# A change to a kernel

A Trainium2 kernel in Tile. Each change is traced through the code before it is run; then its result is given, and at the end why.

## The inputs

From the reference program:

~~~python
D_MODEL = 1024
BATCH = 1
SEQ = 2048
DEPTH = 1
N_META = 16
D_MIX = D_MODEL
GLA_HEADS = 4
GLA_DK = D_MIX // 4 // GLA_HEADS
GLA_DV = D_MIX // 2 // GLA_HEADS
GLA_RANK = 16
GLA_TAU = 16.0
GLA_CHUNK = 64
GLA_PAD = GLA_CHUNK - N_META
SWA_HEADS = 8
SWA_KV_HEADS = 2
SWA_GROUP = SWA_HEADS // SWA_KV_HEADS
SWA_HD = D_MIX // 2 // SWA_HEADS
SWA_WINDOW = 128
SWA_BLOCK = 128
ROPE_DIM = SWA_HD // 4
ROPE_THETA = 500000.0
D_FF = 4 * D_MODEL
EPS = 1e-5
IN_SIZES = (GLA_HEADS * GLA_DK,
            GLA_HEADS * GLA_DK,
            GLA_HEADS * GLA_DV,
            GLA_HEADS * GLA_DV,
            GLA_RANK,
            SWA_HEADS * SWA_HD,
            SWA_KV_HEADS * SWA_HD,
            SWA_KV_HEADS * SWA_HD)
D_IN = sum(IN_SIZES)
kernel_name = "hybrid_gla_swa_sink_meta_layer"
_drawn_inputs = setup_inputs
def setup_inputs(seed: int = 0) -> dict:
    key = jax.random.key(seed)
    ks = jax.random.split(key, 14)
    f32 = jnp.float32
    nrm = lambda k, shape, s: jax.random.normal(k, shape, f32) * s
    return {
        "x": nrm(ks[0], (BATCH, SEQ, D_MODEL), 1.0),
        "meta_tokens": nrm(ks[1], (N_META, D_MODEL), 1.0),
        "norm_mix_w": 1.0 + nrm(ks[2], (DEPTH, D_MODEL), 0.02),
        "w_in": nrm(ks[3], (DEPTH, D_MODEL, D_IN), D_MODEL ** -0.5),
        "w_gate_up": nrm(ks[4], (DEPTH, GLA_RANK, GLA_HEADS * GLA_DK), GLA_RANK ** -0.5),
        "b_gate": nrm(ks[5], (DEPTH, GLA_HEADS * GLA_DK), 0.1),
        "gla_norm_w": 1.0 + nrm(ks[6], (DEPTH, GLA_DV), 0.02),
        "sinks": nrm(ks[7], (DEPTH, SWA_HEADS), 1.0),
        "w_out": nrm(ks[8], (DEPTH, D_MIX, D_MODEL), D_MIX ** -0.5),
        "norm_ff_w": 1.0 + nrm(ks[9], (DEPTH, D_MODEL), 0.02),
        "w_ff1": nrm(ks[10], (DEPTH, D_MODEL, D_FF), D_MODEL ** -0.5),
        "w_ff2": nrm(ks[11], (DEPTH, D_FF, D_MODEL), D_FF ** -0.5),
        "final_norm_w": 1.0 + nrm(ks[12], (D_MODEL,), 0.02),
    }
def setup_inputs(seed=0):
    import zlib
    import numpy as np
    out = dict(_drawn_inputs(seed))
    spreads = {}
    factors = {'norm_mix_w': 3.112,
     'b_gate': 2.82,
     'gla_norm_w': 6.356,
     'sinks': 64.0,
     'norm_ff_w': 10.108,
     'final_norm_w': 8.265}
    for name, (base, spread) in spreads.items():
        noise = np.random.default_rng([zlib.crc32(name.encode()), seed]).standard_normal(out[name].shape)
        drawn = base * np.exp(spread * noise) if base else spread * noise
        out[name] = __import__('jax').numpy.asarray(drawn.astype(out[name].dtype))
    for name, factor in factors.items():
        out[name] = (out[name] * factor).astype(out[name].dtype)
    return out
~~~

## The kernel

This version passes the check below. Parts that the changes do not touch are left out, as marked.

~~~python
import contextlib
import numpy as np
import concourse.bass as bass
import concourse.tile as tile
from concourse import mybir
F32 = mybir.dt.float32
F32R = mybir.dt.float32r
U8 = mybir.dt.uint8
U32 = mybir.dt.uint32
AF = mybir.ActivationFunctionType
ALU = mybir.AluOpType
PSUM = bass.MemoryType.PSUM
DRAM = bass.MemoryType.DRAM
P = 128
D = 1024
L = 2048
KT = 8
# ... lines 18 to 27 left out
PLAIN = 32 - JOINT
GROUPS = [list(range(0, 8))] + ([list(range(8, PLAIN))] if PLAIN > 8 else [])
# ... lines 30 to 35 left out
class Layer:
# ... lines 37 to 51 left out
        for _ in range(n):
# ... lines 53 to 65 left out
    def rsqrt(self, pool, src, n, scale, out, parts=P):
# ... lines 67 to 69 left out
        nc.scalar.activation(y, src, AF.Ln, bias=self.eps[:parts], scale=scale)
# ... lines 71 to 74 left out
    def sumsq_add(self, src, acc, kt, n=NB, parts=P, fast=False):
        nc = self.nc
        if kt == 0:
            nc.scalar.activation(acc, src, AF.Square)
            return
        s = self.np_.tile([P, NB], F32, name="sq", tag="sq", bufs=3)[:parts, :n]
        nc.scalar.activation(s, src, AF.Square)
        (nc.vector if fast else nc.gpsimd).tensor_tensor(acc, acc, s, ALU.add)
    def rstd_bc(self, acc, n=NB, last=None):
        nc = self.nc
        ps = self.px.tile([P, NB], F32, name="psn", tag="sx")[:, :n]
        nc.tensor.matmul(ps, lhsT=self.ones, rhs=acc, start=True, stop=last is None)
        if last is not None:
            nc.tensor.matmul(ps, lhsT=self.ones, rhs=last, start=False, stop=True)
        return self.rsqrt_of(ps, n)
# ... lines 90 to 97 left out
        for j, acc in enumerate(accs):
            nc.tensor.matmul(ps[:, j : j + 1], lhsT=acc, rhs=self.ones[:, :1], start=True, stop=True)
        self.rsqrt(self.np_, ps, m, 1.0 / D, out, parts=n)
    def split_w(self, src, n=1024, key=None):
        nc, wp = self.nc, self.wp
        raw = wp.tile([P, 1024], F32, name="raw", tag="raw")[:, :n]
# ... lines 104 to 107 left out
        wh = wp.tile([P, 1024], F32R, name="wh", tag="wh")[:, :n]
        wl = wp.tile([P, 1024], F32R, name="wl", tag="wl")[:, :n]
        if key in self.low_at:
            nc.sync.dma_start(out=wl.bitcast(F32), in_=self.lows[self.low_at[key], :, :n])
        nc.scalar.activation(wh, raw, AF.Copy)
        if key not in self.low_at:
            nc.vector.tensor_tensor(wl, raw, wh.bitcast(F32), ALU.subtract)
            if key:
                at = self.low_at[key] = len(self.low_at)
                nc.sync.dma_start(out=self.lows[at, :, :n], in_=wl.bitcast(F32))
        return wh, wl
    def unit(self, name, dt=F32R, pool=None):
        pool = pool or self.ap_
        return pool.tile([P, 1024], dt, name=name, tag=pool.name)
    def pair(self, name, dt=F32R, pool=None):
        t = self.unit(name, dt, pool)
        return t[:, :NB], t[:, NB:]
    def halves(self, name, dt, keep=None):
        rest = []
        def half():
            if not rest:
                t = self.unit(name, dt)
                if keep is not None:
                    keep.append(t)
                rest.extend((t[:, :NB], t[:, NB:]))
            return rest.pop(0)
# ... lines 134 to 137 left out
        nc.scalar.activation(h, src, AF.Copy, scale=w)
        nc.vector.scalar_tensor_tensor(l, src, w, h.bitcast(F32), ALU.mult, ALU.subtract)
    def mm3(self, ps, wh, wl, ah, al, first, last, skip=False):
# ... lines 141 to 144 left out
    def product(self, w, act, nk=KT, k0=0, n=NB, pool=None):
        wh, wl = w
# ... lines 147 to 154 left out
    def meta_prep(self, cp):
# ... lines 156 to 160 left out
        nc.sync.dma_start(out=xm[:, :KT, :], in_=self.a["meta"])
        self.macc = cp.tile([P, NM], F32, name="macc", tag="macc")
        self.um = []
        for kt in range(KT):
# ... lines 165 to 167 left out
            self.sumsq_add(xm[:, kt, :], self.macc, kt, NM)
            self.um.append(t)
        self.umd = []
        for kt in range(KT // 2):
            t = self.mp.tile([P, 48], F32R, name=f"umd{kt}", tag=f"umd{kt}")
            nc.vector.tensor_scalar(t, self.ones[:, :48], 0.0, None, ALU.mult)
            lo, d = xm[:, KT + kt, :], xm[:, 2 * KT + kt, :]
            nc.vector.tensor_scalar(lo, xm[:, kt, :], self.nmix[:, kt : kt + 1], None, ALU.mult)
            k2 = kt + KT // 2
# ... lines 177 to 179 left out
            self.umd.append(t)
    def meta_norm(self, cp):
        nc = self.nc
        self.rbm = cp.tile([P, NM], F32, name="rbm", tag="rbm")
        nc.vector.tensor_copy(self.rbm, self.rstd_bc(self.macc, NM))
        self.rtm = cp.tile([NM, 1], F32, name="rtm", tag="rtm")
        self.rstd_tok([self.macc], NM, self.rtm)
    def rope(self, sp, raw, out, cs, n):
        nc = self.nc
        sw = sp.tile([P, NB], F32, name="sw", tag="sw", bufs=1)[:, :n]
        nc.vector.stream_shuffle(sw, raw, [q ^ 8 for q in range(32)])
        nc.vector.tensor_tensor(sw, sw, cs[:, 1, :], ALU.mult)
        nc.vector.tensor_tensor(out, raw, cs[:, 0, :], ALU.mult)
        nc.vector.tensor_tensor(out, out, sw, ALU.add)
    def in_prep(self, blk, between=()):
        nc, a = self.nc, self.a
        acc = self.np_.tile([P, NB], F32, name="acc", tag="acc", bufs=2)
        row = []
        for kt in range(0, KT, 2):
            x = self.xp.tile([P, 1024], F32, name="x", tag="x")
            nc.sync.dma_start(out=x, in_=a["x"][blk, :, kt : kt + 2, :].rearrange("p k c -> p (k c)"))
            for k in range(2):
# ... lines 202 to 204 left out
                self.sumsq_add(xk, acc, kt + k, fast=blk > 0 or kt + k > 5)
                row.append(hl)
# ... lines 207 to 209 left out
    def meta_features(self, f, w, sp):
        nc = self.nc
        ps = self.pd.tile([P, NB], F32, name="psd", tag="d")[:, :48]
        for kt in range(KT):
            wh, wl = w(kt)
            nc.tensor.matmul(ps, lhsT=wh, rhs=self.um[kt], start=kt == 0, stop=False)
            nc.tensor.matmul(ps, lhsT=wl, rhs=self.um[kt], start=False, stop=kt == KT - 1)
# ... lines 217 to 224 left out
        st = sp.tile([P, NB], F32, name="st", tag="st", bufs=3)
# ... lines 226 to 251 left out
    def first_proj(self, sp, wp, pp):
# ... lines 253 to 255 left out
        pss = [[pool.tile([P, NB], F32, name="psd", tag=tag) for _ in feats] for pool, tag in ((self.pd, "d"), (pp, "e"))]
        def load_x(nb, kp):
            t = xs[nb, kp] = wp.tile([P, 1024], F32, name="x", tag="x", bufs=5)
# ... lines 259 to 262 left out
        def load_w(k0, k1):
            n = (k1 - k0) * 384
            t = wp.tile([P, 768], F32, name="raw", tag="w0", bufs=4)
            nc.sync.dma_start(out=t[:, :n], in_=a["w0"][:, k0:k1].rearrange("p k c -> p (k c)"))
            return t[:, :n]
        def split_w(t, k):
            n = t.shape[1]
            h = wp.tile([P, 768], F32R, name="wh", tag="h0", bufs=5)[:, :n]
            l = wp.tile([P, 768], F32R, name="wl", tag="l0", bufs=5)[:, :n]
            nc.scalar.activation(h, t, AF.Copy)
            nc.vector.tensor_tensor(l, t, h.bitcast(F32), ALU.subtract)
            for i in range(n // 384):
                ws.append([(h[:, c], l[:, c]) for c in (slice(i * 384 + f * P, i * 384 + (f + 1) * P) for f in range(3))])
        def split_x(nb, kp, k):
# ... lines 277 to 280 left out
            u[nb].append(hl)
        def squares(nb, kp):
            if kp == 0:
                accs.append(self.np_.tile([P, NB], F32, name="acc", tag="acc", bufs=2))
            for k in range(2):
                self.sumsq_add(xs[nb, kp][:, k * NB : (k + 1) * NB], accs[nb], 2 * kp + k, fast=True)
        def matmuls(nb, k):
            for i in range(3):
                self.mm3(pss[nb][i], *ws[k][i], *u[nb][k], k == 0, k == KT - 1, True)
        raw = {}
        t, src = load_x(0, 0)
        for k in range(2):
            nc.sync.dma_start(out=t[:, k * NB : (k + 1) * NB], in_=src[:, k, :])
            raw[k] = load_w(k, k + 1)
        for k in range(2):
            split_w(raw[k], k)
            split_x(0, 0, k)
            matmuls(0, k)
        for kp in range(1, 4):
            load_x(0, kp)
            raw[kp] = load_w(2 * kp, 2 * kp + 2)
            split_w(raw[kp], 2 * kp)
# ... lines 303 to 307 left out
        for kp in range(4):
# ... lines 309 to 313 left out
            if kp == 0:
                self.more_consts()
                rb.append(self.rstd_bc(accs[0]))
# ... lines 317 to 319 left out
        def rest(nxt):
            next(nxt)
            rb.append(self.rstd_bc(accs[1]))
# ... lines 323 to 331 left out
            for _ in nxt:
# ... lines 333 to 335 left out
    def in_proj(self, hf, sp, pools=None):
        nc, a = self.nc, self.a
        u, rb, accs, cs = [], [], [], []
        def prep(nb, between=()):
            row, acc = self.in_prep(2 * hf + nb, between)
            u.append(row)
            accs.append(acc)
# ... lines 343 to 364 left out
        def values(ch):
            ws = []
            for k0, k1 in ((0, 3), (3, 6), (6, 8)):
                ws.append(self.split_w(a["wv"][ch, :, k0:k1, :].rearrange("p k c -> p (k c)"), (k1 - k0) * VH))
            for j0 in range(0, 8, 2):
                pss = [self.pd.tile([P, NB], F32, name="psd", tag="d")[:, :VH] for _ in range(2)]
                for k0, k1 in ((0, 3), (3, 6), (6, 8)):
                    for j, ps in zip((j0, j0 + 1), pss):
                        c = slice((j % 4) * P, (j % 4 + 1) * P)
                        for kt in range(k0, k1):
# ... lines 375 to 378 left out
                            nc.tensor.matmul(ps, lhsT=al, rhs=wh, start=False, stop=kt == KT - 1)
# ... lines 380 to 382 left out
                    st = sp.tile([P, NB], F32, name="st", tag="st", bufs=3)[:, :VH]
# ... lines 384 to 399 left out
        else:
            ws = [weights(first[0])]
            prep(0, [lambda f=f: ws.append(weights(f)) for f in first[1:]])
            pss = []
            for i, f in enumerate(first):
                pss.append((yield from self.product(ws[i], lambda k: u[0][k])))
                if i == 1:
                    rb.append(self.rstd_bc(accs[0]))
# ... lines 408 to 411 left out
            for i, f in enumerate(first):
                ps = yield from self.product(ws[i], lambda k: u[1][k])
                if i == 0:
                    rb.append(self.rstd_bc(accs[1]))
# ... lines 416 to 439 left out
    def quarters(self, u, rt, sp, cover):
# ... lines 441 to 454 left out
        def split(v, n, src):
            h, l = (tw.tile([P, 1024], F32R, name="t", tag="tw") for _ in range(2))
# ... lines 457 to 478 left out
        b.append(tokens(1, [(sp, "cs", 2), (self.wp, "raw", 3), (self.wp, "raw", 3), (sp, "cs", 2)]))
# ... lines 480 to 487 left out
        for _ in cover:
            pass
        later = [lambda f=f, v=v: f(v) for f in (rest(7, "12"), fourth, rest(5, "11")) for v in range(2)]
        self.value_quarters(q, ws, ops, rt, sp, later)
        self.have_v = 8
        return ops
    def value_weights(self, q, names):
        nc, vw, wv = self.nc, self.vw, self.a["wv"]
        for name in names:
            if name == "22":
                q[name] = [self.wp.tile([P, 1024], F32, name="w22", tag="raw")[:, : 2 * VH] for _ in range(2)]
# ... lines 499 to 506 left out
    def split_half(self, src):
        nc = self.nc
        wh, wl = (self.wp.tile([P, 1024], F32R, name=n, tag=n)[:, : 2 * VH] for n in ("wh", "wl"))
# ... lines 510 to 512 left out
    def value_quarters(self, q, ws, ops, rt, sp, later):
# ... lines 514 to 579 left out
            st = sp.tile([P, NB], F32, name="st", tag="st", bufs=3)[:, :VH]
# ... lines 581 to 586 left out
        at = 2
# ... lines 588 to 597 left out
        for i in range(2):
# ... lines 599 to 604 left out
            later.pop(0)()
        for j0 in (0, 2):
# ... lines 607 to 612 left out
            later.pop(0)()
# ... lines 614 to 617 left out
        pm.append(spare(48))
        meta_out(0, pm[0])
        for n, p in ((4, 6), (6, 7), (8, 4)):
            for i in range(2):
                ahead(n + i + 3)
                if later:
                    later.pop(0)()
# ... lines 625 to 636 left out
        for n, p in ((10, 5), (12, 3)):
            if p == 3:
                self.pair_0 = self.pair_load(F_SK, F_SQ + 1)
                self.split_pair(self.pair_0["w"], self.pair_0["r0"], (1, 2))
# ... lines 641 to 653 left out
    def split_pair(self, w, src, names):
        nc = self.nc
        wh = self.wp.tile([P, 1024], F32R, name="wh", tag="wh")
        wl = self.wp.tile([P, 1024], F32R, name="wl", tag="wl")
# ... lines 658 to 663 left out
    def pair_load(self, f0, f1, tags=(None, None)):
        o = {"f0": f0, "w": {}}
        for i, (f, tag) in enumerate(zip((f0, f1), tags)):
            t = o[f"r{i}"] = self.lent(tag) if tag else self.wp.tile([P, 1024], F32, name="r", tag="raw")
            self.nc.sync.dma_start(out=t, in_=self.a["wf"][f].rearrange("p k c -> p (k c)"))
        return o
    def feature_quarters(self, pairs, ops, sp, evac, tables):
# ... lines 671 to 683 left out
        def sums_a(o):
            o["x"] = self.wp.tile([P, 1024], F32, name="x", tag="raw")
            TT(o["x"][:, up], o["r0"][:, lo], o["r1"][:, lo], ALU.subtract)
            TT(o["r1"][:, lo], o["r1"][:, lo], o["r1"][:, up], ALU.add)
        def sums_b(o):
            TT(o["x"][:, lo], o["r1"][:, lo], o["r0"][:, lo], ALU.subtract)
# ... lines 690 to 698 left out
        for j, (f0, f1) in enumerate(pairs):
            o, nxt = nxt, None
            w, r0, r1, x = o["w"], o["r0"], o["r1"], o["x"]
# ... lines 702 to 711 left out
            TT(r0[:, up], r0[:, up], x[:, lo], ALU.subtract)
# ... lines 713 to 715 left out
            else:
                h, l = (self.np_.tile([P, NB], F32R, name="s4", tag="acc", bufs=2) for _ in range(2))
            nc.scalar.activation(h, r0[:, up], AF.Copy)
            TT(u2, s, b1, ALU.add)
            product(o, b0, 2, False)
            TT(l, r0[:, up], h.bitcast(F32), ALU.subtract)
# ... lines 722 to 731 left out
            if nxt:
                self.split_pair(nxt["w"], nxt["r0"], (1, 2))
# ... lines 734 to 810 left out
    def swa(self, sp):
# ... lines 812 to 820 left out
        for _ in range(START):
# ... lines 822 to 827 left out
        for b in range(nblk):
# ... lines 829 to 837 left out
            blocks.append(self.swa_block(b, sp, qs, [vc] if b == 0 else [prev, vd], prepare if b + 1 < nblk else None))
            prev = vc
            for _ in range(PACE):
# ... lines 841 to 845 left out
    def swa_block(self, b, sp, qs, lhs, prepare):
# ... lines 847 to 851 left out
        for kv in range(2):
            pk.append((yield from self.swa_scores(kv, sp, qs, win, mask)))
# ... lines 854 to 861 left out
        ts.append(self.swa_transposes(sp, pk[1][0], b > 0))
# ... lines 863 to 879 left out
        st = sp.tile([P, 8, 4], F32, name="sst", tag="sst", bufs=2)
# ... lines 881 to 990 left out
        at, n = 0, 512
# ... lines 992 to 1030 left out
    def gla(self, gp):
# ... lines 1032 to 1035 left out
        wh = gp.tile([P, 256], F32R, name="wgh", tag="kT", bufs=1)
# ... lines 1037 to 1053 left out
        for _ in gates:
# ... lines 1055 to 1081 left out
        for _ in outs:
# ... lines 1083 to 1091 left out
    def gla_front(self, gp, lr):
# ... lines 1093 to 1097 left out
        for _ in gates:
# ... lines 1099 to 1213 left out
        st = gp.tile([P, 2, 4], F32, name="gst", tag="gst")
# ... lines 1215 to 1253 left out
    def load_mix(self, blks, mx, pool=None):
        nc = self.nc
        for i, blk in enumerate(blks):
            self.need_mix(4 * blk + 4)
            mx.append([])
            for kt in range(0, KT, 2):
                t = self.wp.tile([P, 1024], F32, name="mx", tag="raw")
                nc.sync.dma_start(out=t, in_=self.mix[blk, :, kt : kt + 2, :].rearrange("p k c -> p (k c)"))
                yield
                for k in range(2):
# ... lines 1264 to 1267 left out
                    mx[i].append((h, l))
# ... lines 1269 to 1272 left out
    def out_proj(self, blk, mx, halloc, acc, after=None, ws=()):
        nc, a = self.nc, self.a
        hs = []
        for m in range(KT):
            w = ws[m] if m < len(ws) else self.split_w(a["wo"][m].rearrange("p k c -> p (k c)"), key=("wo", m))
# ... lines 1278 to 1281 left out
            self.sumsq_add(h, acc, m, fast=True)
            hs.append(h)
# ... lines 1284 to 1288 left out
        return self.np_.tile([P, NB], F32, name="acc", tag="acc", bufs=2)
    def trunk(self, blk, ahead_of, hid_unit, last):
        nc, a = self.nc, self.a
        ahead, mx = self.ahead or self.start_mix([blk])
        for _ in ahead:
            pass
        self.ahead = None
        acc = self.acc_tile()
# ... lines 1297 to 1301 left out
        for m in range(KT):
            f.append(self.pair("f"))
# ... lines 1304 to 1306 left out
        def up(ff):
            w = self.split_w(a["w1"][ff].rearrange("p k c -> p (k c)"), key=("w1", ff))
            ps = yield from self.product(w, lambda k: f[k])
            if not rb:
                rb.append(self.rstd_bc(acc))
                self.rms.append(rb[0])
# ... lines 1313 to 1328 left out
        def down(g):
            group = groups[g]
            for m in range(KT):
# ... lines 1332 to 1334 left out
                if g == len(groups) - 1:
                    if m % 2:
                        nc.sync.dma_start(out=self.hpart[blk, :, m - 1 : m + 1, :], in_=two(units[m // 2]))
                    if not last and m >= 2:
                        self.ahead = self.ahead or ahead_of()
                        for _ in range(2 if len(group) < 8 else 3):
# ... lines 1341 to 1353 left out
    def outputs(self, blk, tiles):
        nc = self.nc
        acc = self.acc_tile()
        for m in range(KT):
            self.sumsq_add(tiles[m], acc, m, fast=True)
            if m % 2:
                yield
        rf = self.rstd_bc(acc)
        yield
        for m in range(KT + 1):
            if m < KT:
                h = tiles[m]
                nc.vector.scalar_tensor_tensor(h, h, self.nfin[:, m : m + 1], rf, ALU.mult, ALU.mult)
            if m:
# ... lines 1368 to 1377 stand in the diff
        at = 0
        while at < len(group):
            k = group[at] % 8
            n = min(8 - k, len(group) - at)
            src = self.a["w2"][group[at] // 8, m, :, k : k + n, :].rearrange("p k c -> p (k c)")
            self.nc.sync.dma_start(out=t[:, at * P : (at + n) * P], in_=src)
            at += n
    def held_units(self, hid, pools):
        for pool in pools:
            u = self.unit("hid", F32R, pool)
            self.nc.sync.dma_start(out=u.bitcast(F32), in_=self.held[len(hid)])
            hid.append((u[:, :NB], u[:, NB:]))
    def stage(self, blks, ax, hb, pq, spots):
# ... lines 1391 to 1393 left out
        st = dict(blks=blks, ax=ax, hb=hb, pq=pq, ops=ops, hu=hu, rb=[])
        def op_hi(n, src):
            h, l = self.unit("oh", F32R, spots[n].pop(0)), self.unit("ol", F32R, spots[n].pop(0))
            nc.scalar.activation(h, src, AF.Copy)
            for c in (slice(0, NB), slice(NB, 1024)):
                ops[n].append((h[:, c], l[:, c]))
# ... lines 1400 to 1402 left out
        st.update(op_hi=op_hi, normed=normed)
        return st
    def joint_pair(self, blks, ax, hb, pq):
        nc, a = self.nc, self.a
        spots = {1: [ax] * 4, 2: [ax] * 4, 6: [None] * 4, 5: [None] * 4, 7: [hb] * 4, 4: [hb] + [None] * 3, 3: [ax] * 4}
        st = self.stage(blks, ax, hb, pq, spots)
        st.update(tail=False, rb=self.rms, t1=[None, None])
# ... lines 1410 to 1412 left out
        def load(j):
            for u in range(4):
                t = self.unit("hu", F32, ax)
                nc.sync.dma_start(out=two(t), in_=self.hmid[blks[j], :, 2 * u : 2 * u + 2, :])
                hu[j].append(t)
# ... lines 1418 to 1427 left out
        def prefetch():
# ... lines 1429 to 1445 left out
            for _ in mix:
                yield
            self.cov_load(st, 0)
            self.cov_load(st, 1)
# ... lines 1450 to 1452 left out
    def joint_run(self, st):
        nc = self.nc
        for _ in self.prefetch:
            pass
        self.cov_split(st, 0)
        st["hid"], st["units"], st["acc"] = st["mx"][0], [], self.acc_tile()
        for u in range(4):
            t = self.unit("h", F32)
            nc.sync.dma_start(out=two(t), in_=self.a["x"][2, :, 2 * u : 2 * u + 2, :])
            st["units"].append(t)
        st["hs"] = [st["units"][m // 2][:, (m % 2) * NB : (m % 2 + 1) * NB] for m in range(KT)]
        with self.tc.manual_schedule():
            self.ordered(st)
    def cov_load(self, st, m):
        nc = self.nc
        raw = self.wp.tile([P, 1024], F32, name="raw", tag="raw")
        wl = self.wp.tile([P, 1024], F32R, name="wl", tag="wl")
        if st["tail"]:
            self.w2_load(raw, GROUPS[0], m)
        else:
            nc.sync.dma_start(out=raw, in_=self.a["wo"][m].rearrange("p k c -> p (k c)"))
        nc.sync.dma_start(out=wl.bitcast(F32), in_=self.lows[self.low_at[("w2", 0, m) if st["tail"] else ("wo", m)]])
        st.setdefault("cov_raw", {})[m] = raw, wl
    def cov_split(self, st, m):
        raw, wl = st["cov_raw"].pop(m)
        wh = self.wp.tile([P, 1024], F32R, name="wh", tag="wh")
        self.nc.scalar.activation(wh, raw, AF.Copy)
        st.setdefault("cov_w", {})[m] = wh, wl
    def tail_pair(self, blks, ax, hb, pq):
        nc, a = self.nc, self.a
        spots = {1: [ax] * 4, 2: [ax] * 4, 6: [ax] * 4, 5: [hb] * 4, 7: [ax] * 4, 4: [hb] + [None] * 3, 3: [None] * 4}
        st = self.stage(blks, ax, hb, pq, spots)
        st.update(tail=True, t1=[ax, ax], hs=self.left[0], rb=[self.rb2], hid=[])
        ahead, mx = self.ahead
        self.ahead = None
        acc = st["acc"] = self.acc_tile()
        hu, normed, op_hi = st["hu"], st["normed"], st["op_hi"]
        for u in range(4):
            t = self.unit("hu", F32)
            nc.sync.dma_start(out=two(t), in_=self.hres[0, :, 2 * u : 2 * u + 2, :])
            hu[0].append(t)
        def scale(m, h):
            nc.scalar.activation(h, h, AF.Copy, scale=self.nff[:, m : m + 1])
        done = []
        def after(m, h):
            nc.sync.dma_start(out=self.hres[1, :, m, :], in_=h)
            done.append((m, h))
            if m:
# ... lines 1501 to 1507 stand in the diff
                    scale(k, hu[0][k // 2][:, (k % 2) * NB : (k % 2 + 1) * NB])
            if m in (4, 5):
                normed(hu[0][2 * m - 8], 0)
                normed(hu[0][2 * m - 7], 0)
            if m in (6, 7):
                op_hi(m - 5, hu[0][2 * m - 12])()
# ... lines 1514 to 1523 stand in the diff
        for _ in self.finish:
            pass
        self.cov_split(st, 0)
        with self.tc.manual_schedule():
            self.ordered(st)
    def ordered(self, st):
        nc, a = self.nc, self.a
        tail, blks, ax, hb, pq = (st[n] for n in ("tail", "blks", "ax", "hb", "pq"))
        hu, rb, ops, op_hi, normed = (st[n] for n in ("hu", "rb", "ops", "op_hi", "normed"))
        hs1, hid3, w_hi = st["hs"], st["hid"], self.w_hi
        nj, j0, full = (16, 0, 14) if tail else (JOINT // 2, PLAIN // 2, JOINT // 2)
        hops = self.hops if tail else self.hops_j
        lo_half, up_half = slice(0, NB), slice(NB, 1024)
        TT = nc.vector.tensor_tensor
        W = {}
        def raw_tile(name):
            return self.wp.tile([P, 1024], F32, name=name, tag="raw")
        def w_load(j, i):
            t = W.setdefault(j, {})[f"r{i}"] = raw_tile("r")
            nc.sync.dma_start(out=t, in_=a["w1"][2 * (j0 + j) + i].rearrange("p k c -> p (k c)"))
# ... lines 1544 to 1559 stand in the diff
            W[j][5], W[j][4] = halves_of(w)
        def sum_d(j):
            r0 = W[j]["r0"]
            TT(r0[:, up_half], r0[:, up_half], W[j]["x"][:, lo_half], ALU.subtract)
        def hi_d(j):
            src = W[j]["r0"][:, up_half]
            h, l = self.pair("s4")
            nc.scalar.activation(h, src, AF.Copy)
            W[j][3] = h, l
            W[j]["lo_d"] = lambda: TT(l, src, h.bitcast(F32), ALU.subtract)
        lows = {}
        def hi(n, u, src):
            lows[n, u] = op_hi(n, src)
        b11, b21, b12, b22 = hu[0][:2], hu[0][2:], hu[1][:2], hu[1][2:]
        t1 = [None, None]
        def sum_1(u):
            t1[u] = self.unit("t1", F32, st["t1"][u])
# ... lines 1577 to 1582 left out
        def sum_4(u):
            TT(b21[u], b21[u], b11[u], ALU.subtract)
        add_up = lambda: (sums(0), sum_d(0))
        now = 0
        if not tail:
            chain = [
                (1.23, 0, lambda: sum_1(0)),
                (1.23, 0, lambda: sum_2(0)),
                (1.23, 0, lambda: sum_1(1)),
                (1.23, 0, lambda: sum_2(1)),
                (1.23, 6, lambda: lows[6, 0]()),
                (1.23, 6, lambda: lows[6, 1]()),
                (0, 0, lambda: hi(5, 0, t1[0])),
# ... lines 1596 to 1611 stand in the diff
                (1.23, 7, lambda: lows[7, 0]()),
                (1.23, 7, lambda: lows[7, 1]()),
                (0, 0, lambda: hi_d(0)),
                (0, 0, lambda: hi(4, 0, b21[0])),
                (0.69, 8, lambda: W[0]["lo_d"]()),
                (0, 0, lambda: hi(4, 1, b21[1])),
                (1.23, 4, lambda: lows[4, 0]()),
                (1.23, 4, lambda: lows[4, 1]()),
                (0, 0, lambda: hi(3, 0, b22[0])),
                (0, 0, lambda: hi(3, 1, b22[1])),
                (1.23, 3, lambda: lows[3, 0]()),
                (1.23, 3, lambda: lows[3, 1]()),
            ]
        else:
            chain = [
                (3.0, 0, lambda: rb.append(self.rsqrt_of(psn))),
# ... lines 1628 to 1630 left out
                (1.23, 0, lambda: normed(b22[1], 1)),
                (1.23, 0, lambda: sum_1(0)),
                (1.23, 0, lambda: sum_2(0)),
                (1.23, 0, lambda: sum_1(1)),
                (1.23, 0, lambda: sum_2(1)),
                (1.23, 6, lambda: lows[6, 0]()),
# ... lines 1637 to 1643 stand in the diff
                (1.23, 6, lambda: W[0]["lo_b"]()),
                (0, 0, lambda: hi(5, 1, t1[1])),
                (0, 0, lambda: hi_c(0)),
                (1.23, 5, lambda: lows[5, 0]()),
                (1.23, 0, lambda: sum_3(1)),
                (1.23, 5, lambda: lows[5, 1]()),
                (0, 0, lambda: hi(7, 0, b12[0])),
                (1.23, 5, lambda: W[0]["lo_c"]()),
                (0, 0, lambda: hi(7, 1, b12[1])),
                (1.23, 0, lambda: sum_4(0)),
                (1.23, 7, lambda: lows[7, 0]()),
                (1.23, 0, lambda: sum_4(1)),
                (1.23, 7, lambda: lows[7, 1]()),
                (0, 0, lambda: hi_d(0)),
                (0, 0, lambda: hi(4, 0, b21[0])),
                (0.69, 8, lambda: W[0]["lo_d"]()),
                (0, 0, lambda: hi(4, 1, b21[1])),
                (1.23, 4, lambda: lows[4, 0]()),
                (1.23, 4, lambda: lows[4, 1]()),
                (0, 0, lambda: hi(3, 0, b22[0])),
                (0, 0, lambda: hi(3, 1, b22[1])),
                (1.23, 3, lambda: lows[3, 0]()),
                (1.23, 3, lambda: lows[3, 1]()),
            ]
        budget = 0.0
        def work(us):
            nonlocal budget
            budget += us
            while chain and budget >= chain[0][0] and (len(chain[0]) < 4 or now >= chain[0][3]):
                cost, _, fn = chain.pop(0)[:3]
                budget -= cost
                fn()
        def need(n):
            while any(c[1] == n for c in chain):
                work(max(chain[0][0] - budget, 0))
        psn, adds = None, None
        def cov_add(m, ps):
            TT(hs1[m], hs1[m], ps, ALU.add)
# ... lines 1682 to 1698 stand in the diff
            for k in range(4 * half, 4 * half + 4):
                c = slice(k * P, (k + 1) * P)
                self.mm3(ps, wh[:, c], wl[:, c], *hid3[k], k == 0, k == 7)
            if i == 1 and tail:
                psn = self.px.tile([P, NB], F32, name="psn", tag="sx")
                nc.tensor.matmul(psn, lhsT=self.ones, rhs=st["acc"], start=True, stop=True)
# ... lines 1705 to 1717 stand in the diff
            t = f_state[u] = self.unit("h1", F32)
            nc.sync.dma_start(out=two(t), in_=self.hone[u])
        def f_square(u, i):
            nonlocal f_acc
            if f_acc is None:
                f_acc = self.acc_tile()
            self.sumsq_add(f_state[u][:, i * NB : (i + 1) * NB], f_acc, 2 * u + i, fast=True)
        def f_norm():
            f_state["rf"] = self.rstd_bc(f_acc)
        def f_scale(u, i):
            h = f_state[u][:, i * NB : (i + 1) * NB]
            m = 2 * u + i
# ... lines 1730 to 1736 stand in the diff
                later += [lambda u=u, i=i, of=of: of(u, i) for i in range(2)]
            if of is f_square:
                later += [lambda: None, f_norm]
        def pair_product(ps, w, n, first):
            wh, wl = w
# ... lines 1742 to 1765 left out
        def close_2(o):
            TT(o["u2"], o["c11"], o["t5"], ALU.add)
            o["t4"], _ = self.pair("t4", F32)
            TT(o["t4"], o["s"], o["u2"], ALU.subtract)
        if tail:
# ... lines 1771 to 1777 left out
        for j in range(nj):
# ... lines 1779 to 1781 left out
            for slot, (n, b) in enumerate(((1, "b0"), (6, "b1"), (2, "b0"), (5, "b2"), (7, "b1"), (4, "b3"), (3, "b2"))):
# ... lines 1783 to 1785 left out
                for i in range(2):
                    if str(i) in todo:
                        w_load(j + 1, i)
# ... lines 1789 to 1798 left out
                pair_product(o[b], W[j][n], n, n in (1, 6, 5, 4))
                if slot == 0:
                    if old and j > 1:
                        close_0(old)
                    if j:
                        hi_d(j)
                        W[j]["lo_c"]()
                elif slot == 1:
                    if mids and j > 1:
                        close_1(old)
                    if j:
                        W[j]["lo_d"]()
# ... lines 1811 to 1818 left out
                elif slot == 3:
# ... lines 1820 to 1822 left out
                    if j == nj - 1 and not tail:
# ... lines 1824 to 1833 left out
                if "a" in todo:
                    hi_a(j + 1)
                if "A" in todo:
                    W[j + 1]["lo_a"]()
                if "s" in todo:
                    sums(j + 1)
                if "b" in todo:
                    hi_b(j + 1)
                if slot == 5:
                    relu2(o["c11"])
                if "B" in todo:
                    W[j + 1]["lo_b"]()
                if "c" in todo:
                    hi_c(j + 1)
# ... lines 1848 to 1850 left out
                if j >= 2 and slot in (3, 6, 0) and later:
                    later.pop(0)()
# ... lines 1853 to 1857 left out
        while later:
            later.pop(0)()
        if not tail:
# ... lines 1861 to 1864 left out
        if not tail:
# ... lines 1866 to 1868 left out
            self.left = hs[1], W2.wo
            return
        for _ in self.last_down(blks, hs, units, hid, ws, rest, pq):
            pass
    def last_down(self, blks, hs, units, hid, ws, rest, pq):
        nc = self.nc
        pools = ((self.pd, "d"), (pq, "q"))
        def final(nb, c, acc, sq=None):
            n = c.stop - c.start
            rf = self.rstd_bc(acc[:, c], n, sq)
            yield
            for m in (0, 1, 4, 5):
                h = units[nb][m % 2][m // 4].rearrange("p (two c) -> p two c", two=2)[:, :, c]
                o = self.unit("o", F32).rearrange("p (k c) -> p k c", k=1024 // n)[:, :2, :]
# ... lines 1883 to 1886 left out
        for nb, c in [(0, slice(0, NB)), (1, slice(0, 256)), (1, slice(256, NB))]:
            n = c.stop - c.start
            tail = nb == 1 and c.stop == NB
# ... lines 1890 to 1893 left out
            for m in range(KT):
                ps = yield from self.product(ws[m], lambda k: tuple(t[:, c] for t in hid[k][nb]), 4, 0, n, pools[m % 2])
                while rest and nb == 0:
                    rest.pop(0)()
# ... lines 1898 to 1912 left out
                if m in (2, 4, 5) if tail else m > 0:
                    next(todo, None)
                yield
            if tail:
                late = None
                self.warm_up(5)
            for _ in todo:
                pass
            todo = final(nb, c, acc, sq if tail else None)
            if tail:
                next(todo)
            weigh(KT - 2)
            weigh(KT - 1)
        for _ in todo:
            pass
    def drive(self, dense, until=lambda: False):
        for _ in dense:
# ... lines 1930 to 1939 left out
    def run(self):
# ... lines 1941 to 1950 left out
        with (
            tc.tile_pool(name="scratch", bufs=1, space=DRAM) as dr,
            tc.tile_pool(name="const", bufs=1) as cp,
            tc.tile_pool(name="norm", bufs=1) as self.np_,
            tc.tile_pool(name="wts", bufs=3) as self.wp,
# ... lines 1956 to 1959 left out
        ):
            self.feat = dr.tile([TB, P, NFEAT, NB], F32, name="feat", tag="feat")
            self.vals = dr.tile([L // P, P, VC], F32, name="vals", tag="vals")
            self.mix = dr.tile([TB, P, KT, NB], F32, name="mix", tag="mix")
            self.hres = dr.tile([2, P, KT, NB], F32, name="hres", tag="hres")
            self.hops = dr.tile([7, 7, P, 2, NB], F32, name="hops", tag="hops")
            self.hops_j = dr.tile([JOINT // 4, 7, P, 2, NB], F32, name="hops_j", tag="hops_j")
            self.hmid = dr.tile([2, P, KT, NB], F32, name="hmid", tag="hmid")
            self.hpart = dr.tile([2, P, KT, NB], F32, name="hpart", tag="hpart")
            self.lows = dr.tile([KT + PLAIN + KT * len(GROUPS), P, 1024], F32, name="lows", tag="lows")
            self.held = dr.tile([8, P, 1024], F32, name="held", tag="held")
# ... lines 1971 to 1997 left out
            ):
# ... lines 1999 to 2002 left out
                with left:
                    for dense, alone in ((first, 0), (self.in_proj(1, sa), 2)):
                        for _ in range(alone):
# ... lines 2006 to 2009 left out
                hb = rest.enter_context(tc.tile_pool(name="hb", bufs=5, side="right"))
                hid_unit = lambda ff: self.unit("hid", F32R, hb if ff % 9 < 5 else self.ap_)
                self.drive(self.trunk(0, lambda: self.start_mix([1]), hid_unit, False))
                last = self.trunk(1, None, lambda ff: self.unit("hid", F32R, hb if ff < 5 else self.ap_), True)
                self.drive(last, lambda: self.half_way)
                self.need_mix(16)
            with (
                tc.tile_pool(name="ax", bufs=16) as ax,
                tc.tile_pool(name="pq", bufs=3, space=PSUM) as pq,
# ... lines 2019 to 2023 left out
class Second:
# ... lines 2025 to 2034 left out
    def __init__(self, lay, ax, hb, pq, groups, flip, k0, hops, srcs):
        self.lay, self.nc, self.a, self.ax, self.hb, self.pq = lay, lay.nc, lay.a, ax, hb, pq
        self.w_hi, self.k0, self.hops, self.srcs = lay.w_hi, k0 // 2, hops, srcs
# ... lines 2038 to 2040 left out
        for pairs in groups:
            n = len(pairs)
            for p, (op, quad, cont, name, alu) in enumerate(self.ORDER):
                for q, kp in enumerate(pairs):
                    self.steps.append(
# ... lines 2046 to 2048 left out
            for q, kp in enumerate(pairs):
                for p, fn in enumerate((self.sum_1, self.sum_3, self.sum_2, self.sum_4)):
# ... lines 2051 to 2053 left out
        self.R, self.B, self.w, self.b, self.acc, self.low = {}, {}, {}, {}, {}, {}
# ... lines 2055 to 2074 left out
        self.hid, self.ws, self.raw = [None] * 4, [None] * 8, {}
    def add_last(self):
        for k, at in enumerate((34, 36, 39, 40)):
            self.job(at - 4, self.load_hid, k)
            self.job(at, self.split_hid, k)
        for mp, at in enumerate((42, 44, 45, 47)):
            self.job(at - 5, self.load_w, mp)
            self.job(at, self.split_ws, mp)
    def add_mix(self, st):
        lay, end = self.lay, len(self.steps)
        lay.ahead = lay.start_mix([3], self.ax)
        self.wo = []
# ... lines 2087 to 2091 left out
        def wo_load():
            self.raw["wo"] = lay.wp.tile([P, 1024], F32, name="raw", tag="raw")
            self.nc.sync.dma_start(out=self.raw["wo"], in_=self.a["wo"][0].rearrange("p k c -> p (k c)"))
        def wo_split():
            w, lo = lay.w_hi(self.raw["wo"])
            lo()
            self.wo.append(w)
        self.job(end - 6, wo_load)
        self.job(end - 1, wo_split)
    def job(self, at, fn, *args, front=False):
        jobs = self.jobs.setdefault(at, [])
        jobs.insert(0 if front else len(jobs), lambda: fn(*args))
    def load_r(self, kp, quad):
        t = self.R[kp, quad] = self.lay.unit("rw", F32, self.ax)
        k = 2 * (self.k0 + kp)
        src = self.a["w2q"][k : k + 2, :, quad * NB : (quad + 1) * NB]
        self.nc.sync.dma_start(out=two(t), in_=src.rearrange("k p c -> p k c"))
    def load_b(self, s):
        st = self.steps[s]
        t = self.B[s] = self.lay.unit("b", F32)
        self.nc.sync.dma_start(out=two(t), in_=self.hops[st["kp"], st["op"]])
    def load_acc(self, name, j, odd, pool=None):
        self.acc[name] = []
        for u in range(2):
            t = self.lay.unit("acc", F32, pool)
            src = self.srcs[j].rearrange("p (q two) c -> p two q c", two=2)[:, odd, 2 * u : 2 * u + 2, :]
            self.nc.sync.dma_start(out=two(t), in_=src)
            self.acc[name].append(t)
    def load_hid(self, k):
        t = self.raw["h", k] = self.lay.unit("b", F32)
        self.nc.sync.dma_start(out=two(t), in_=self.lay.hlast[k])
    def load_w(self, mp):
        t = self.raw["w", mp] = self.lay.wp.tile([P, 1024], F32, name="raw", tag="raw")
        self.nc.sync.dma_start(out=two(t), in_=self.a["w2"][3, 2 * mp : 2 * mp + 2, :, 4:8].rearrange("m p k c -> p m (k c)"))
    def split(self, src):
        nc = self.nc
        h, l = self.lay.unit("h", F32R, self.ax), self.lay.unit("l", F32R, self.ax)
# ... lines 2129 to 2131 left out
    def split_hid(self, k):
        self.hid[k] = self.split(self.raw["h", k])
    def split_ws(self, mp):
        self.ws[2 * mp : 2 * mp + 2] = self.split(self.raw["w", mp])
# ... lines 2136 to 2144 left out
    def sum_4(self, kp):
        self.combine(kp, 1, 1, 0, ALU.subtract)
    def sum_acc(self, out, x, y, u):
        self.nc.vector.tensor_tensor(self.acc[out][u], self.acc[x][u], self.acc[y][u], ALU.subtract)
    def prepare_hi(self, s):
        st = self.steps[s]
        self.w[s], w_lo = self.w_hi(self.R[st["kp"], st["quad"]])
        h, l = self.lay.unit("bh", F32R, self.hb), self.lay.unit("bl", F32R)
# ... lines 2153 to 2155 left out
    def prepare_lo(self, s):
        w_lo, h, l = self.low.pop(s)
# ... lines 2158 to 2170 left out
    def do(self, at):
        for fn in self.jobs.pop(at, ()):
            fn()
    def run(self):
# ... lines 2175 to 2182 left out
        for s, st in enumerate(self.steps):
            i = st["bank"]
            if st["first"] and not st["cont"]:
                pool, tag = pools[i]
                banks[i] = [pool.tile([P, NB], F32, name="psw", tag=tag) for _ in range(3)]
# ... lines 2188 to 2198 left out
        acc = self.acc
        tiles = {n: [acc[n][m // 2][:, (m % 2) * NB : (m % 2 + 1) * NB] for m in range(4)] for n in ("c11", "c21", "e", "f")}
        hs = [[None] * KT for _ in range(2)]
# ... lines 2202 to 2205 left out
        for u in range(2):
            rest.append(lambda u=u: nc.vector.tensor_tensor(acc["e"][u], acc["e"][u], acc["c21"][u], ALU.add))
            rest.append(lambda u=u: nc.vector.tensor_tensor(acc["f"][u], acc["e"][u], acc["f"][u], ALU.subtract))
# ... lines 2209 to 2218 left out
def layout(inp):
    f = {k: np.asarray(v) for k, v in inp.items()}
    A = {}
    A["x"] = f["x"][0].T.reshape(KT, P, TB, NB).transpose(2, 1, 0, 3)
    A["meta"] = f["meta_tokens"].T.reshape(KT, P, NM).transpose(1, 0, 2)
    vecs = [f[n].reshape(KT, P).T for n in ("norm_mix_w", "norm_ff_w", "final_norm_w")]
# ... lines 2225 to 2228 left out
    A["wf"] = np.stack([w[:, c].reshape(KT, P, P).transpose(1, 0, 2) for c in cols])
    A["w0"] = A["wf"][[F_Q, F_Q + 1, F_K]].transpose(1, 2, 0, 3).reshape(P, KT, 384)
    vc = np.concatenate([np.arange(512, 1024), np.arange(1536, 1552), np.arange(2192, 2320)])
    A["wv"] = w[:, vc].reshape(KT, P, 2, VH).transpose(2, 1, 0, 3)
    rows = np.concatenate([np.arange(512)] + [c - 1552 + 512 for c in sq])
    A["wo"] = f["w_out"][0][rows].reshape(KT, P, KT, P).transpose(2, 1, 0, 3)
    A["w1"] = f["w_ff1"][0].reshape(KT, P, 32, P).transpose(2, 1, 0, 3)
    A["w2"] = f["w_ff2"][0].reshape(4, 8, P, KT, P).transpose(0, 3, 2, 1, 4)
# ... lines 2237 to 2266 left out
def kernel(**inputs):
# ... lines 2268 to 2272 left out
    out = nc.dram_tensor("out", (TB, P, KT, NB), F32, kind="ExternalOutput").ap()
# ... lines 2274 to 2279 left out
~~~

## The check

Each version is built for the chip and then run in the instruction-level simulator with its race detector on. The run must end, and the outputs must be finite and agree with the reference within bounds. A version can fail by a data race, a semaphore race, a deadlock, NaN or inf, wrong values, a read of memory that it has not written, or a refusal by the build. The simulator fills memory that was never written with NaN and refuses most reads of bytes that still belong to an earlier tile. Tile gives a tile its slot at its first write; tiles of one tag take their slots in the order in which the code first writes them, while other ready work may be reordered; a deadlock over slots is found when the kernel is built.

## Change 1, to the kernel above

~~~diff
--- before.py
+++ after.py
@@ -1368,10 +1368,10 @@
                 nc.sync.dma_start(out=self.out[blk, :, m - 1, :], in_=tiles[m - 1])
             if m % 2 == 0:
                 yield
-    def w_hi(self, src):
+    def w_hi(self, src, own=False):
         nc = self.nc
         wh = self.wp.tile([P, 1024], F32R, name="wh", tag="wh")
-        wl = self.wp.tile([P, 1024], F32R, name="wl", tag="wl")
+        wl = self.unit("wl", F32R) if own else self.wp.tile([P, 1024], F32R, name="wl", tag="wl")
         nc.scalar.activation(wh, src, AF.Copy)
         return (wh, wl), lambda: nc.vector.tensor_tensor(wl, src, wh.bitcast(F32), ALU.subtract)
     def w2_load(self, t, group, m):
@@ -1501,7 +1501,7 @@
                 scale(*done[m - 1])
             if m == KT - 1:
                 scale(m, h)
-            for _ in range((2, 2, 0, 2, 1, 1, 1, 1)[m]):
+            for _ in range((2, 2, 0, 2, 2, 2, 1, 0)[m]):
                 next(self.finish, None)
             if m in (2, 3):
                 for k in range(4 * m - 8, 4 * m - 4):
@@ -1514,10 +1514,10 @@
                 op_hi(m - 5, hu[0][2 * m - 11])()
             if m == 3:
                 self.held_units(st["hid"], [hb] * 5)
-            if m == 7:
-                self.cov_load(st, 0)
-                self.cov_load(st, 1)
+            if m == 6:
                 self.held_units(st["hid"], [None] * 3)
+            if m > 5:
+                self.cov_load(st, m - 6)
         for _ in ahead:
             pass
         yield from self.out_proj(blks[1], mx[0], self.halves("h", F32, hu[1]), acc, after, self.left[1])
@@ -1544,16 +1544,16 @@
         def halves_of(w):
             return [tuple(t[:, c] for t in w) for c in (lo_half, up_half)]
         def hi_a(j):
-            w, W[j]["lo_a"] = w_hi(W[j]["r0"])
+            w, W[j]["lo_a"] = w_hi(W[j]["r0"], tail and j == 0)
             W[j][1], W[j][2] = halves_of(w)
         def sums(j):
             r0, r1 = W[j]["r0"], W[j]["r1"]
-            x = W[j]["x"] = raw_tile("x")
+            x = W[j]["x"] = self.unit("x", F32) if tail and j == 0 else raw_tile("x")
             TT(x[:, up_half], r0[:, lo_half], r1[:, lo_half], ALU.subtract)
             TT(r1[:, lo_half], r1[:, lo_half], r1[:, up_half], ALU.add)
             TT(x[:, lo_half], r1[:, lo_half], r0[:, lo_half], ALU.subtract)
         def hi_b(j):
-            w, W[j]["lo_b"] = w_hi(W[j]["x"])
+            w, W[j]["lo_b"] = w_hi(W[j]["x"], tail and j == 0)
             W[j][6], W[j][7] = halves_of(w)
         def hi_c(j):
             w, W[j]["lo_c"] = w_hi(W[j]["r1"])
@@ -1596,16 +1596,16 @@
                 (1.23, 0, lambda: sum_3(0)),
                 (0, 0, lambda: hi(5, 1, t1[1])),
                 (1.23, 5, lambda: lows[5, 0]()),
-                (0, 0, lambda: hi_a(0), 7),
                 (1.23, 0, lambda: sum_3(1)),
+                (1.23, 5, lambda: lows[5, 1]()),
+                (1.23, 0, lambda: sum_4(0)),
+                (1.23, 0, lambda: sum_4(1)),
+                (0, 0, lambda: hi_a(0), 12),
                 (1.23, 1, lambda: W[0]["lo_a"]()),
-                (1.23, 5, lambda: lows[5, 1]()),
-                (2.8, 0, add_up, 12),
-                (0, 0, lambda: hi_b(0)),
-                (1.23, 0, lambda: sum_4(0)),
-                (0, 0, lambda: hi_c(0)),
+                (2.8, 0, add_up),
+                (0, 0, lambda: hi_b(0), 14),
                 (1.23, 6, lambda: W[0]["lo_b"]()),
-                (1.23, 0, lambda: sum_4(1)),
+                (0, 0, lambda: hi_c(0), 16),
                 (1.23, 5, lambda: W[0]["lo_c"]()),
                 (0, 0, lambda: hi(7, 0, b12[0]), 16),
                 (0, 0, lambda: hi(7, 1, b12[1])),
@@ -1637,7 +1637,7 @@
                 (0, 0, lambda: hi_a(0)),
                 (1.23, 6, lambda: lows[6, 1]()),
                 (1.23, 1, lambda: W[0]["lo_a"]()),
-                (2.8, 0, add_up, 12),
+                (2.8, 0, add_up, 10),
                 (0, 0, lambda: hi_b(0)),
                 (0, 0, lambda: hi(5, 0, t1[0])),
                 (1.23, 0, lambda: sum_3(0)),
@@ -1682,17 +1682,20 @@
             if tail:
                 nc.sync.dma_start(out=self.hone[m // 2, :, m % 2, :], in_=hs1[m])
                 return
-            self.sumsq_add(hs1[m], st["acc"], m, fast=True)
+            if m:
+                self.sumsq_add(hs1[m - 1], st["acc"], m - 1, fast=True)
             if m % 2:
                 nc.sync.dma_start(out=self.hres[0, :, m - 1 : m + 1, :], in_=two(st["units"][m // 2]))
         for i in range(16):
             m, half = i // 2, i % 2
             now = i
             if i % 2 == 0:
+                if i // 2 + 1 < 8:
+                    self.cov_split(st, i // 2 + 1)
                 if i // 2 + 2 < 8:
                     self.cov_load(st, i // 2 + 2)
-            if i in (6, 11):
-                w_load(0, int(i == 11))
+            if i in (6, 9 if tail else 11):
+                w_load(0, int(i > 6))
             if half == 0:
                 ps = self.pd.tile([P, NB], F32, name="psd", tag="d")
             wh, wl = st["cov_w"][m]
@@ -1705,13 +1708,12 @@
             if adds:
                 cov_add(*adds)
             adds = (m, ps) if half else None
-            if i % 2 == 0 and i // 2 + 1 < 8:
-                self.cov_split(st, i // 2 + 1)
-            if i >= 2:
+            if i >= (2 if tail else 0):
                 work(2.72 - ((0.69 if tail else 1.38) if half == 0 else 0))
         cov_add(*adds)
         now = 16
         if not tail:
+            self.sumsq_add(hs1[KT - 1], st["acc"], KT - 1, fast=True)
             budget = 0.0
         f_acc, f_state = None, {}
         def f_load(u):
@@ -1730,7 +1732,9 @@
             nc.vector.scalar_tensor_tensor(h, h, self.nfin[:, m : m + 1], f_state["rf"], ALU.mult, ALU.mult)
             if i:
                 nc.sync.dma_start(out=self.out[1, :, m - 1 : m + 1, :], in_=two(f_state[u]))
-        later = [] if tail else [lambda: setattr(self, "rb2", self.rstd_bc(st["acc"]))]
+        later = []
+        if not tail:
+            later.append(lambda: setattr(self, "rb2", self.rstd_bc(st["acc"])))
         for of in (f_square, f_scale) if tail else ():
             for u in range(4):
                 later += [lambda u=u: f_load(u), lambda: None, lambda: None]
~~~

### Trace

1. Hunks in order.
 - `w_hi(src, own=False)`: with `own`, `wl` comes from `self.unit` (pool `ap_`) instead of tag `wl` of `wts`. `wh` stays in tag `wh`.
 - `after`: counts for `self.finish` become (2,2,0,2,2,2,1,0). `held_units(..., [None]*3)` moves to m == 6. `cov_load(0)` runs at m = 6 and `cov_load(1)` at m = 7.
 - `hi_a`, `hi_b`, `sums`: for tail with j == 0, `wl` and `x` come from `ap_`.
 - Joint chain: reordered, with gates 12 on `hi_a`, 14 on `hi_b`, 16 on `hi_c`.
 - Tail chain: the gate of `add_up` goes from 12 to 10.
 - `cov_add`: the square of m lags by one, and the last is added after the loop.
 - Cover loop: `cov_split` goes to the top of even i, before `cov_load`. The tail loads r1 at i = 9. `work` starts at i = 0 for joint.
 - `later`: the same content, built in two statements.

2. Lagged squares. `cov_add(0)` adds none. `cov_add(1)` squares hs1[0] with kt = 0, which writes `acc`. `cov_add(7)` squares hs1[6]. After the loop `sumsq_add(hs1[KT - 1], ...)` takes 7. All eight are present, each after its own `TT(hs1[m], ...)`, and `rb2` is queued in `later` afterwards. In the tail, `cov_add` returns earlier and is untouched.

3. Split before load. At i = 0, `cov_split(1)` pops `cov_raw[1]`, loaded before the loop in both callers. At i = 2, `cov_split(2)` pops what i = 0 loaded. At i = 12, `cov_split(7)` pops what i = 10 loaded. No key is missing.

4. Tag `raw` (3 slots), joint. i = 6 has raw5 and r0; i = 10 has raw7 and r0; i = 11 adds r1, making three. At i = 12 the split reads raw7, then `sums(0)` takes x, and the live set is r0, r1, x. In the tail, i = 8 leaves raw6 and r0, i = 9 adds r1, and i = 10 splits raw6 before loading raw7. x is in `ap_`. Both fit.

5. Names read before they exist? Joint `hi_a(0)` waits for 12 and r0 was loaded at i = 6; `add_up` follows it and r1 came at i = 11. Tail `add_up` waits for 10 and r1 came at i = 9. Tail `hi_a(0)` has no gate. The printed costs ahead of it are 3.0 + 1.23 × 6, plus lines 1628 to 1630, which are left out. The line after them is a `normed` at 1.23 and `b12`, `b22` have four units, so three more at 1.23 fit: 14.07 in all. The tail's budget is 2.03 on even i and 2.72 on odd i from i = 2, so 14.25 at i = 7. That is after r0's load.

6. Tag `wl`, 3 slots. Joint: wl7 is loaded at i = 10 into wl4's slot. `hi_a` at 12 takes wl5's, `hi_b` at 14 wl6's, `hi_c` at 16 wl7's. In the tail only `hi_c` uses this tag, so after m = 5 it has a slot beside wl6 and wl7.

7. Tag `wh`, 3 slots, joint. At i = 12 live are wh6, wh7 and `hi_a`'s. `hi_b` at 14 replaces wh6, whose last matmul is i = 13. `hi_c` at 16 replaces wh7. The gates keep each in order.

8. Tag `wh`, tail: does `hi_c` still come after `cov_split(7)`? Before the change the gate of 12 ensured it, since i = 12 ran `cov_split` ahead of `work`. Now `add_up` opens at 10 while `cov_split(7)` still stands at i = 12. Running the budget:
 - Spent through `lo_a`: 3.0 + 4 × 1.23 (normed) + 4 × 1.23 (sums) + 3 × 1.23 = 16.53.
 - Earned through i = 9: 4 × 2.03 + 4 × 2.72 = 19.00, so 2.47 is left.
 - i = 10: 4.50. `add_up` leaves 1.70; `hi_b(0)` and `hi(5, 0, ...)` are free; `sum_3(0)` leaves 0.47. `lo_b` costs 1.23 and stops.
 - i = 11: 0.47 + 2.72 = 3.19. `lo_b` leaves 1.96; `hi(5, 1, ...)` is free; then `(0, 0, lambda: hi_c(0))` is free and runs.

 So `hi_c(0)` is written at i = 11, one trip before `cov_split(7)`.

9. Order of first writes in `wh` is then: `hi_a`, ..., wh6 (top of i = 10), `hi_b` (i = 10), `hi_c` (i = 11), wh7 (i = 12). `hi_b` can wait for wh5, last read at i = 11. `hi_c` can wait for wh6, last read at i = 13; its matmuls need nothing from the blocked ScalarE writes. After that the three slots hold `hi_a`, `hi_b` and `hi_c`.

10. Who frees one for wh7? `hi_a`'s halves are W[0][1] and W[0][2], `hi_b`'s are 6 and 7, `hi_c`'s are 5 and 4. All are read by `pair_product(o[b], W[j][n], ...)` in the j loop, after the cover loop. The m = 7 cover matmuls at i = 14, 15 read `st["cov_w"][7]` and precede those products on TensorE. `self.ordered(st)` runs inside `manual_schedule`, and the Trainium skill says matmuls start and complete in program order. wh7 waits for the products, the products stand behind m = 7, and m = 7 waits for wh7. This is a cycle. The `own` argument relieves `wl` only, and `wh = self.wp.tile(..., tag="wh")` keeps the pool's bufs=3.

11. How much does this depend on lines 1628 to 1630? `hi_c` would slip past i = 11 only if they cost more than 3.69 + 1.96 = 5.65. If they cost less, `hi_c` comes no later. Three `normed` lines at 1.23 leave clear room.

12. Remaining places. `cov_load(0)` at m = 6 holds one `raw` and one `wl` slot while `split_w` for m = 7 needs one of each, so two remain. The assignment of `self.finish` is left out; it gets 11 steps by m = 6 against 10 by m = 7 before. The depth of `ap_` is not printed, so three more units there (x and two wl) cannot be totalled. The new `wl` and `x` are SBUF units written by VectorE and read by TensorE or ScalarE, with dtypes F32R and F32 as before.

13. Weighing. Squares, splits, `raw`, `wl` and the joint chain hold up. The tail chain's earlier gate lets `hi_c(0)` take the third `wh` slot before the last cover weight, and nothing frees a slot until work queued behind that weight. The expectation is a slot cycle, found at build, before any value could go wrong. What remains uncertain is the hidden cost of three chain lines.

Verdict before the run: it deadlocks (chance of passing: 14 in 100).

### Result

The version deadlocked.

~~~text
DeadlockException: Deadlock detected!
Tile oh_13635 (needed by I-13637, InstActivation from kernel.py::1397) is waiting for a slot of tag 'hb' of pool 'hb' (bufs=5); all of that tag's slots are held by hid_13189, hid_13191, hid_13193, hid_13195, hid_13197.
If the tiles on a line above must be live at the same time, raise bufs= for their tag or give some of them another tag.
  line 2278, in kernel: with tile.TileContext(nc) as tc:
~~~

## Trying a fix

The message: oh_13635, written by the activation at line 1397, which is `op_hi`, needs a slot of `hb` (bufs=5), and five `hid` tiles hold them all. In the tail only operands 5 and 4 use `hb`, so this is `hi(5, 0, t1[0])`; the holders are the units of `held_units(st["hid"], [hb] * 5)`. Every cover weight reads them, so the first ones are free only after the matmuls of m = 7 at i = 14. The gate change `add_up, 10` lets `hi(5, 0)` run at i = 10, ahead of `cov_split(7)` at i = 12. Under `manual_schedule` ScalarE stops there, wh7 is never written and m = 7 never runs. A repair must put `hi(5, 0)` behind `cov_split(7)`. A gate on that entry keeps the earlier `add_up` and `hi_b`, and also holds back `hi_c`, which step 9 put ahead of wh7.

~~~diff
--- before.py
+++ after.py
@@ -1640,5 +1640,5 @@
                 (2.8, 0, add_up, 10),
                 (0, 0, lambda: hi_b(0)),
-                (0, 0, lambda: hi(5, 0, t1[0])),
+                (0, 0, lambda: hi(5, 0, t1[0]), 12),
                 (1.23, 0, lambda: sum_3(0)),
                 (1.23, 6, lambda: W[0]["lo_b"]()),
~~~

At i = 12 the last split precedes `work`, so `hi(5, 0)` waits only for matmuls whose weights are ready. In tag `wh`, `hi_b` follows wh5, wh7 follows wh6 and `hi_c` follows wh7's last read, without a cycle. Budget left after `hi_b` reaches 6.45 at i = 12, as it did before the change, and `cov_add(5)` is already issued. The remaining risk is the unprinted depth of `ap_`, which now carries x and two wl units. Chance of passing: 86 in 100.

The patched version passed the check.

The run confirms that holding `hi(5, 0, t1[0])` until i = 12 cures the deadlock, though it was not run on a chip. It gives up the early `sum_3(0)` and `lo_b` as well, since entries behind the gate wait; `add_up` keeps gate 10. Moving `hi(5, 0)` is not the only way to free it, as "must" has it: more `bufs` for `hb`, or another pool for that operand, would do so where space allows, but would leave `hi_c(0)` ahead of wh7. The i = 10 in the cause and the 6.45 in the forecast rest on left-out lines 1628 to 1630, which neither text says. `ap_` sufficed here; its depth stays unknown. The `wh` order was not tested alone.

## Why change 1 failed

The deciding rule comes from the code and the message: a slot is reused only after its last reader, and in a fixed engine order a write that waits for a slot also holds back what stands behind it. Before the change `add_up` had gate 12, and the loop ran `cov_split(7)` ahead of `work` in that trip, so `hi(5, 0, t1[0])` waited only for matmuls that could run.

On a chip. The build stops while the instructions are being ordered, so no program exists and nothing reaches a chip.

The trace in hindsight. A deadlock in the tail was foretold, but through another tag; the message names `hb`, not `wh`. Step 8 decided it: gate 10 against the split at i = 12. Its budget recounts: 19.00 earned, 16.53 spent, 2.47 left, then 4.50 and 1.70. Step 8 calls `hi(5, 0, ...)` free. It costs no budget, but it needs an `hb` slot, so ScalarE stops there before `hi_c(0)`. Step 12 asked about `ap_` and never counted `hb`. It also leaves out VectorE as a reader of `x`: `sum_d` and `lo_b` read it. The `wh` cycle of steps 9 and 10 follows from the code as a second fault once `hb` is set aside; it was not run alone, and the patched version lacks it, since the gate also puts `hi_c(0)` after the split of m = 7. Steps 5, 8 and 11 guessed at left-out chain lines. The depth of `ap_` stays open.

To carry over. When a gate in a hand-ordered chain is lowered, list every entry it releases, those of zero cost included, and check the slot of each tile they write against holders whose last reader still needs an instruction queued later on the same engine.
